# A change to a kernel

A Trainium2 kernel in raw Bass. Each change is traced through the code before it is run; then its result is given, and at the end why.

## The inputs

From the reference program:

~~~python
D_MODEL = 1024
BATCH = 1
SEQ = 1024
DEPTH = 1
CHUNK = 64
Q_BLOCK = 128
HEAD_DIM = 64
DA_HEADS = 4
DA_VDIM = 2 * HEAD_DIM
DA_QK_WIDTH = DA_HEADS * 2 * HEAD_DIM
DA_WIDTH = DA_HEADS * DA_VDIM
SB_HEADS = 8
SB_WIDTH = SB_HEADS * HEAD_DIM
MIX_WIDTH = DA_WIDTH + SB_WIDTH
IN_WIDTH = 2 * DA_QK_WIDTH + DA_WIDTH + 3 * SB_WIDTH
ROPE_THETA = 500000.0
ROPE_DIM = HEAD_DIM // 4
PEER_HEADS = 8
PEER_QDIM = 256
PEER_HALF = PEER_QDIM // 2
N_KEYS = 128
N_EXPERTS = N_KEYS * N_KEYS
PEER_TOPK = 16
PEER_TOKEN_BLOCK = 128
EPS = 1e-6
kernel_name = "hybrid_diffattn_stickbreaking_peer"
_drawn_inputs = setup_inputs
def setup_inputs(seed: int = 0) -> dict:
    key = jax.random.key(seed)
    ks = jax.random.split(key, 12)
    f32 = jnp.float32
    nrm = lambda k, shp, sc: jax.random.normal(k, shp, f32) * sc
    return {
        "x": nrm(ks[0], (BATCH, SEQ, D_MODEL), 1.0),
        "norm1_g": 1.0 + nrm(ks[1], (DEPTH, D_MODEL), 0.02),
        "w_in": nrm(ks[2], (DEPTH, D_MODEL, IN_WIDTH), D_MODEL ** -0.5),
        "da_qk_norm_g": 1.0 + nrm(ks[3], (DEPTH, 2, HEAD_DIM), 0.02),
        "da_lambda": nrm(ks[4], (DEPTH, 4, HEAD_DIM), 0.1),
        "da_subln_g": 1.0 + nrm(ks[5], (DEPTH, DA_VDIM), 0.02),
        "w_out": nrm(ks[6], (DEPTH, MIX_WIDTH, D_MODEL), MIX_WIDTH ** -0.5),
        "norm2_g": 1.0 + nrm(ks[7], (DEPTH, D_MODEL), 0.02),
        "peer_wq": nrm(ks[8], (DEPTH, D_MODEL, PEER_HEADS * PEER_QDIM), D_MODEL ** -0.5),
        "peer_keys": nrm(ks[9], (DEPTH, PEER_HEADS, 2, N_KEYS, PEER_HALF), PEER_HALF ** -0.5),
        "peer_u": nrm(ks[10], (DEPTH, N_EXPERTS, D_MODEL), D_MODEL ** -0.5),
        "peer_v": nrm(ks[11], (DEPTH, N_EXPERTS, D_MODEL), PEER_HEADS ** -0.5),
    }
def setup_inputs(seed=0):
    import zlib
    import numpy as np
    out = dict(_drawn_inputs(seed))
    spreads = {}
    factors = {'da_lambda': 126.824, 'da_subln_g': 2.898, 'norm2_g': 4.259}
    for name, (base, spread) in spreads.items():
        noise = np.random.default_rng([zlib.crc32(name.encode()), seed]).standard_normal(out[name].shape)
        drawn = base * np.exp(spread * noise) if base else spread * noise
        out[name] = __import__('jax').numpy.asarray(drawn.astype(out[name].dtype))
    for name, factor in factors.items():
        out[name] = (out[name] * factor).astype(out[name].dtype)
    return out
~~~

## The kernel

This version passes the check below. Parts that the changes do not touch are left out, as marked.

~~~python
import concourse.bass as bass
from concourse import mybir
from contextlib import ExitStack
F = mybir.dt.float32
R = mybir.dt.float32r
U32 = mybir.dt.uint32
ACT = mybir.ActivationFunctionType
ALU = mybir.AluOpType
AX = mybir.AxisListType
P = 128
T = 1024
D = 1024
C = D // P
TB = T // P
HALF = 512
PEER_HEADS = 8
K = 16
NK = 128
PICKS = PEER_HEADS * K
GB = 2
TD = T - GB * P
LOW = -3.0e38
EPS = 1e-6
def project(nc, a_hi, a_lo, ident, cos_d, sin_d, x_d, norm_g_d, w_d, qk_g_d, q_hi_d, q_lo_d, k_hi_d, k_lo_d,
            v_d, mask_raw, mask, unit, lam, sub_g, mask_da_d, mask_sb_d, lam_d, sub_g_d, first_pair, pair_in):
    G = 6
    ITEMS = 8
    HD = 64
    NH = HALF // HD
    ROT = HD // 4 // 2
    with ExitStack() as c:
        def sb(name, shape, dt=F):
            return c.enter_context(nc.sbuf_tensor(name, shape, dt))
        def sem(name):
            return c.enter_context(nc.semaphore(name))
        qk = sb("qk", [P, 2, TB, HALF])
        w_raw = sb("w_raw", [P, C, HALF])
        w_hi = sb("w_hi", [P, 2, C, HALF], R)
        w_lo = sb("w_lo", [P, 2, C, HALF], R)
        x = qk[:, 1].rearrange("p (r h) n -> p r (h n)", h=2)
        gain = sb("gain", [P, D])
        qk_gain = sb("qk_gain", [P, 2, HD])
        cos = sb("cos", [P, TB, ROT])
        sin = sb("sin", [P, TB, ROT])
        spare = sb("spare", [P, 4, TB // 2 * NH * ROT])
        sq = sb("sq", [P, 2, HALF])
        st = gain.rearrange("p (s n) -> p s n", s=2)
        st_hi = sb("st_hi", [P, 2, HALF], R)
        st_lo = sb("st_lo", [P, 2, HALF], R)
        ss = sb("ss", [P, TB])
        rstd = sb("rstd", [P, TB])
        qk_ss = sb("qk_ss", [P, 2, TB, NH])
        qk_rstd = sb("qk_rstd", [P, 2, TB, NH])
        neg_half = sb("neg_half", [P, TB * NH])
        tr_ps = c.enter_context(nc.psum_tensor("tr_ps", [P, 2, C, P], F))
        pr_ps = c.enter_context(nc.psum_tensor("pr_ps", [P, 4, HALF], F))
        x_in = [sem(f"x_in{n}") for n in range(4)]
        small_in = sem("small_in1")
        later_in = sem("later_in1")
        w_in = sem("w_in")
        const_ok = sem("const_ok")
        ss_ok = sem("ss_ok")
        var_ok = sem("x_var_ok")
        rstd_ok = sem("x_rstd_ok")
        xs_ok = sem("xs_ok")
        tr_ok = sem("tr_ok")
        hi_ok = sem("a_hi_ok1")
        lo_ok = sem("a_lo_ok1")
        w_hi_ok = sem("w_hi_ok")
        w_lo_ok = sem("w_lo_ok")
        pr_ok = sem("pr_ok")
        copied = sem("copied")
        sq_ok = sem("qk_sq_ok")
        qss_ok = sem("qss_ok")
        qvar_ok = sem("qvar_ok")
        qrstd_ok = sem("qrstd_ok")
        scaled = sem("scaled")
        gained = sem("gained")
        rot_mul = sem("rot_mul")
        rot_ok = sem("rot_ok")
        qt_ok = sem("qt_ok")
        st_ok = sem("st_ok")
        st_lo_ok = sem("st_lo_ok")
# ... lines 84 to 97 stand in the diff
                if tb >= 4:
                    sp.wait_ge(tr_ok, tb - 3)
                sp.dma_start(x[:, tb % 4], x_d[tb * P:(tb + 1) * P, :]).then_inc(x_in[tb % 4], 16)
            def load_w(g):
                if g:
                    sp.wait_ge(w_lo_ok, 4 * g)
                sp.dma_start(w_raw[:, :, :], w_d[:, g * HALF:(g + 1) * HALF]
                             .rearrange("(c p) n -> p c n", p=P)).then_inc(w_in, 16)
            def store(n):
                what, k = stores[n]
                m = kind_index(n)
                sp.wait_ge(st_ok, n + 1)
                if what[0] == "v":
                    cols = slice(0, HALF) if what == "va" else slice(HALF, D)
                    sp.dma_start(v_d[k * P:(k + 1) * P, cols], st[:, m % 2]).then_inc(v_out[m % 2], 16)
                    return
                cols = slice((k % 2) * HALF, (k % 2) * HALF + HALF)
                pair = k // 2 + (4 if what[1] == "b" else 0)
                hi_d, lo_d = (q_hi_d, q_lo_d) if what[0] == "q" else (k_hi_d, k_lo_d)
                sp.dma_start(hi_d[pair][:, cols], st_hi[:, m % 2].bitcast(F)).then_inc(qk_out[m % 2], 16)
                sp.wait_ge(st_lo_ok, m + 1)
                sp.dma_start(lo_d[pair][:, cols], st_lo[:, m % 2].bitcast(F)).then_inc(qk_out[m % 2], 16)
            load_x(0)
            sp.dma_start(gain[:, :], norm_g_d.unsqueeze(0).to_broadcast([P, D])).then_inc(small_in, 16)
            sp.dma_start(qk_gain[:, :, :], qk_g_d.unsqueeze(0).to_broadcast([P, 2, HD])).then_inc(small_in, 16)
            sp.dma_start(cos[:, :, :], cos_d.rearrange("(b p) r -> p b r", p=P)).then_inc(small_in, 16)
            sp.dma_start(sin[:, :, :], sin_d.rearrange("(b p) r -> p b r", p=P)).then_inc(small_in, 16)
            for tb in range(1, 4):
                load_x(tb)
            load_w(0)
            for tb in range(4, TB):
                load_x(tb)
            sp.dma_start(mask_raw[:, 0], mask_da_d).then_inc(later_in, 16)
            sp.dma_start(mask_raw[:, 1], mask_sb_d).then_inc(later_in, 16)
            sp.dma_start(lam[:, :, :], lam_d.unsqueeze(0).to_broadcast([P, 4, HD])).then_inc(later_in, 16)
            sp.dma_start(sub_g[:, :], sub_g_d.unsqueeze(0).to_broadcast([P, P])).then_inc(later_in, 16)
# ... lines 134 to 147 stand in the diff
                sp.wait_ge(v_out[n], 16 * ITEMS)
                sp.wait_ge(qk_out[n], 32 * 2 * ITEMS)
        @block.gpsimd
        def _(pool):
            pool.memset(neg_half[:, :], -0.5).then_inc(const_ok, 1)
            pool.wait_ge(const_ok, 1)
            def split_low(g, part):
                s = slice(2 * part, 2 * part + 2)
                pool.wait_ge(w_hi_ok, 4 * g + part + 1)
                pool.tensor_tensor(w_lo[:, g % 2, s], w_raw[:, s], w_hi[:, g % 2, s].bitcast(F),
                                   ALU.subtract).then_inc(w_lo_ok, 1)
            for tb in range(TB):
# ... lines 160 to 167 stand in the diff
                        split_low(g + 1, part)
                if g < 2:
                    pool.wait_ge(qvar_ok, g + 1)
                    pool.tensor_tensor(qk_rstd[:, g].rearrange("p b h -> p (b h)"),
                                       qk_ss[:, g].rearrange("p b h -> p (b h)"), neg_half[:, :],
                                       ALU.pow).then_inc(qrstd_ok, 1)
        @block.scalar
        def _(act):
            def split_high(g, part):
                s = slice(2 * part, 2 * part + 2)
                act.wait_ge(w_in, 16 * (g + 1))
                if g >= 2:
                    act.wait_ge(pr_ok, ITEMS * (g - 1))
                act.activation(w_hi[:, g % 2, s], w_raw[:, s], ACT.Copy).then_inc(w_hi_ok, 1)
            def take_block(tb):
                act.wait_ge(tr_ok, tb + 1)
                act.activation(a_hi[:, :, tb * P:(tb + 1) * P], tr_ps[:, tb % 2], ACT.Copy).then_inc(hi_ok, 1)
            def out_slot(n):
                m = kind_index(n)
                is_v = stores[n][0][0] == "v"
                if m >= 2:
                    act.wait_ge((v_out if is_v else qk_out)[m % 2], (16 if is_v else 32) * (m // 2))
                return (st if is_v else st_hi)[:, m % 2]
            for tb in range(TB + 1):
                if tb < TB:
                    act.wait_ge(x_in[tb % 4], 16 * (tb // 4 + 1))
                    if tb:
                        act.wait_ge(ss_ok, tb)
                    act.activation(spare[:, :, :].rearrange("p a b -> p (a b)"), x[:, tb % 4], ACT.Square,
# ... lines 197 to 204 stand in the diff
                    n = ITEMS * g + k
                    if g < 2:
                        act.wait_ge(pr_ok, n + 1)
                        act.activation(qk[:, g, k], pr_ps[:, n % 4], ACT.Copy)
                        if n >= 2:
                            act.wait_ge(qss_ok, n - 1)
                        act.activation(sq[:, n % 2], pr_ps[:, n % 4], ACT.Square).then_inc(copied, 1)
                    else:
                        slot = out_slot(stored)
                        act.wait_ge(pr_ok, n + 1)
                        act.activation(slot, pr_ps[:, n % 4], ACT.Copy,
                                       scale=HD ** -0.5 if g == 3 else 1.0).then_inc(st_ok, 1)
# ... lines 217 to 229 stand in the diff
            def low(tb):
                dve.wait_ge(hi_ok, tb + 1)
                s = slice(tb * P, (tb + 1) * P)
                dve.tensor_tensor(a_lo[:, :, s], tr_ps[:, tb % 2], a_hi[:, :, s].bitcast(F),
                                  ALU.subtract).then_inc(lo_ok, 1)
            def mean_square(tb):
                dve.wait_ge(ss_ok, tb + 1)
                dve.tensor_scalar(ss[:, tb:tb + 1], ss[:, tb:tb + 1], 1.0 / D, EPS, ALU.mult,
                                  ALU.add).then_inc(var_ok, 1)
            dve.wait_ge(small_in, 64)
            mean_square(0)
            for tb in range(TB + 1):
                if tb < TB:
                    dve.wait_ge(rstd_ok, tb + 1)
                    dve.scalar_tensor_tensor(out=x[:, tb % 4], in0=x[:, tb % 4], scalar=rstd[:, tb:tb + 1],
                                             in1=gain[:, :], op0=ALU.mult, op1=ALU.mult).then_inc(xs_ok, 1)
                if tb + 1 < TB:
# ... lines 247 to 252 stand in the diff
                m = kind_index(n)
                if what[1] == "a":
                    src = tr_ps[:, k // 2 % 2, 4 * (k % 2):4 * (k % 2) + 4].rearrange("p a b -> p (a b)")
                else:
                    src = pr_ps[:, k % 4]
                dve.wait_ge(st_ok, n + 1)
# ... lines 259 to 267 stand in the diff
                    dve.wait_ge(copied, n + 1)
                    dve.tensor_reduce(qk_ss[:, g, k], sq[:, n % 2].rearrange("p (h d) -> p h d", d=HD), AX.X,
# ... lines 270 to 277 stand in the diff
                                  .to_broadcast([P, TB * NH, HD]), ALU.mult).then_inc(scaled, 1)
                dve.wait_ge(scaled, g + 1)
                dve.tensor_tensor(flat, flat, qk_gain[:, g].unsqueeze(1).to_broadcast([P, TB * NH, HD]),
                                  ALU.mult).then_inc(gained, 1)
                dve.wait_ge(gained, g + 1)
                for part in range(2):
                    m = 2 * g + part
                    bs = slice(4 * part, 4 * part + 4)
                    q = qk[:, g, bs].rearrange(heads, d=HD)
                    q1, q2 = q[:, :, :, 0:ROT], q[:, :, :, ROT:2 * ROT]
                    co = cos[:, bs].unsqueeze(2).to_broadcast([P, 4, NH, ROT])
                    si = sin[:, bs].unsqueeze(2).to_broadcast([P, 4, NH, ROT])
                    t = [spare[:, n].rearrange("p (b h r) -> p b h r", b=4, h=NH) for n in range(4)]
                    if m:
                        dve.wait_ge(rot_ok, m)
                    dve.tensor_tensor(t[0], q1, co, ALU.mult)
                    dve.tensor_tensor(t[1], q2, si, ALU.mult)
                    dve.tensor_tensor(t[2], q2, co, ALU.mult)
                    dve.tensor_tensor(t[3], q1, si, ALU.mult).then_inc(rot_mul, 1)
# ... lines 297 to 311 stand in the diff
                for ch in range(C):
                    last = pe.transpose(tr_ps[:, tb % 2, ch], x[:, tb % 4, ch * P:(ch + 1) * P], ident[:, :])
                last.then_inc(tr_ok, 1)
            def item(g, k):
                n = ITEMS * g + k
                if 4 <= n < 4 + 2 * ITEMS:
                    pe.wait_ge(copied, n - 3)
# ... lines 319 to 325 stand in the diff
                    cols = slice(k // 2 * P, k // 2 * P + P)
                    passes = [(w[:, s, ch, cols], a[:, ch, wide]) for ch in range(C)
                              for w, a in ((w_hi, a_hi), (w_hi, a_lo), (w_lo, a_hi))]
                else:
                    rows = slice(k * P, (k + 1) * P)
                    passes = [(a[:, ch, rows], w[:, s, ch]) for ch in range(C)
                              for a, w in ((a_hi, w_hi), (a_lo, w_hi), (a_hi, w_lo))]
# ... lines 333 to 354 stand in the diff
        with ExitStack() as first:
            def sb(name, shape, dt=F):
                return first.enter_context(nc.sbuf_tensor(name, shape, dt))
            self.gain = sb("gain3", [P, D])
            self.w_raw = sb("w_raw3", [P, C, HALF])
            self.xs = sb("xs", [P, 2, D])
            self.keysT = sb("keysT", [P, 2 * PEER_HEADS, NK])
            self.w_hi = sb("w_hi3", [P, 2, C, HALF], R)
            self.w_lo = sb("w_lo3", [P, 2, C, HALF], R)
            self.h = sb("h", [P, TB, D])
            self.key_top = self.h[:, 0].rearrange("p (b n k) -> p b n k", b=4, k=K)
            self.key_ix = self.h[:, 1].bitcast(U32).rearrange("p (b n k) -> p b n k", b=4, k=K)
        def sb(name, shape, dt=F):
            return c.enter_context(nc.sbuf_tensor(name, shape, dt))
        self.u_raw = sb("u_raw", [P, C, P])
        self.u_hi, self.u_lo = [], []
        for n in range(2):
            self.u_hi.append(sb(f"u_hi{n}", [P, C, P], R))
            self.u_lo.append(sb(f"u_lo{n}", [P, C, P], R))
        self.row_hot = sb("row_hot", [P, 2, 8, NK])
        self.col_gate = sb("col_gate", [P, 2, 8, NK])
        self.hid = sb("hid", [P, 2, TD])
        self.best = sb("best", [P, PEER_HEADS, K])
        self.pick = sb("pick", [P, PEER_HEADS, K], U32)
        self.share = sb("share", [P, PEER_HEADS, K])
        self.col_t = sb("col_t", [P, P])
        self.score = sb("score", [P, 2 * PEER_HEADS, NK])
        self.found = sb("found", [P, GB, D])
        self.stage = sb("stage", [P, 2, NK, 64])
        self.top = sb("top", [P, PEER_HEADS, 2, K])
        self.top_ix = sb("top_ix", [P, PEER_HEADS, 2, K], U32)
        self.top_ixf = sb("top_ixf", [P, PEER_HEADS, 2, K])
        self.pick_part = sb("pick_part", [P, 2, PEER_HEADS, K], U32)
        self.expert = sb("expert", [P, 2, PEER_HEADS, K])
        self.row_t = sb("row_t", [P, P])
        self.g_t = sb("g_t", [P, P])
        self.pick_u = sb("pick_u", [P, GB, PICKS], U32)
        self.pick_share = sb("pick_share", [P, GB, PICKS])
        self.u_in = sem("u_in")
        self.u_hi_ok = sem("u_hi_ok")
        self.u_lo_ok = sem("u_lo_ok")
        self.q_ok = sem("q_ok")
        self.top_ok = sem("top_ok3")
        self.sc_out = sem("sc_out")
def route(nc, block, sem, m, a_hi, a_lo, x_first, ident, x_d, w_out_d, norm_g_d, wq_d, keysT_d, h_d, uT_d, score_d):
    G = 6
    ITEMS = 8
    KEYS = 2 * PEER_HEADS
    with ExitStack() as c:
        def sb(name, shape, dt=F):
            return c.enter_context(nc.sbuf_tensor(name, shape, dt))
        w_raw, w_hi, w_lo, h, xs, gain, keysT = m.w_raw, m.w_hi, m.w_lo, m.h, m.xs, m.gain, m.keysT
        qT = xs[:, 0].rearrange("p (s n) -> p s n", s=2)
        rest = xs[:, 1, 0:HALF].rearrange("p (b n) -> p b n", b=4)
        sc = xs[:, 1, HALF:D].rearrange("p (b n) -> p b n", b=4)
        top, top_ix = m.key_top, m.key_ix
        tick = sb("tick3", [P, 4])
        ss = sb("ss3", [P, TB])
        rstd = sb("rstd3", [P, TB])
        neg_half = sb("neg_half3", [P, 1])
        pr_ps = m.banks[:, 0:4]
        tr_ps = m.banks[:, 4:6].rearrange("p b (c n) -> p (b c) n", c=C // 2)
        sc_ps = m.banks[:, 6:8].rearrange("p s (b n) -> p s b n", b=4)
        x_in = sem("x_in3")
        small_in = sem("small_in3")
        first_in = [sem(f"first_in3{n}") for n in range(4)]
        first_hi = sem("first_hi3")
        first_lo = [sem(f"first_lo3{n}") for n in range(4)]
        w_in = sem("w_in3")
        w_hi_ok = sem("w_hi_ok3")
        w_lo_ok = sem("w_lo_ok3")
        u_in, u_hi_ok, u_lo_ok = m.u_in, m.u_hi_ok, m.u_lo_ok
        const_ok = sem("const_ok3")
        pr_ok = sem("pr_ok3")
        added = sem("h_added")
        h_out = sem("h_out")
        ss_ok = sem("ss_ok3")
        var_ok = sem("var_ok3")
        rstd_ok = sem("rstd_ok3")
        xs_ok = sem("xs_ok3")
        tr_ok = sem("tr_ok3")
        hi_ok = sem("hi_ok3")
        lo_ok = sem("lo_ok3")
# ... lines 438 to 445 left out
        SCORED = 4 * ITEMS
        @block.sync
        def _(sp):
            def load_w(g):
# ... lines 450 to 453 left out
                else:
                    sp.wait_ge(w_lo_ok, 4 * (g - 1))
                sp.dma_start(w_raw[:, :, :], src.rearrange("(c p) n -> p c n", p=P)).then_inc(w_in, 16)
            def load_u(j):
                sp.dma_start(m.u_raw[:, :, :], uT_d[j]).then_inc(u_in, 16)
            for part in range(4):
                s = slice(2 * part, 2 * part + 2)
                sp.dma_start(w_raw[:, s], w_out_d[2 * part * P:(2 * part + 2) * P, 0:HALF]
# ... lines 462 to 471 left out
            for n in range(SCORED):
                if n == ITEMS:
                    load_w(4)
                if n == 2 * ITEMS:
                    load_w(5)
                if n == 3 * ITEMS:
# ... lines 478 to 488 left out
        def _(pool):
            pool.memset(neg_half[:, :], -0.5).then_inc(const_ok, 1)
            pool.wait_ge(const_ok, 1)
            def split_low(g):
                for part in range(4):
                    s = slice(2 * part, 2 * part + 2)
                    pool.wait_ge(w_hi_ok, g)
                    pool.tensor_tensor(w_lo[:, g % 2, s], w_raw[:, s], w_hi[:, g % 2, s].bitcast(F),
                                       ALU.subtract).then_inc(w_lo_ok, 1)
            for part in (0, 2):
                s = slice(2 * part, 2 * part + 2)
                pool.wait_ge(first_hi, part + 1)
                pool.tensor_tensor(w_lo[:, 0, s], w_raw[:, s], w_hi[:, 0, s].bitcast(F),
                                   ALU.subtract).then_inc(first_lo[part], 1)
            split_low(1)
            for tb in range(TB):
# ... lines 505 to 507 left out
                if tb == 2:
                    split_low(2)
            for g in range(3, G):
                split_low(g)
            pool.wait_ge(u_hi_ok, 1)
            pool.tensor_tensor(m.u_lo[0][:, :, :], m.u_raw[:, :, :], m.u_hi[0][:, :, :].bitcast(F), ALU.subtract).then_inc(u_lo_ok, 1)
        @block.scalar
        def _(act):
            def split_high(g):
                act.wait_ge(w_in, 16 * g)
                if g >= 2:
                    act.wait_ge(pr_ok, ITEMS * (g - 1))
                act.activation(w_hi[:, g % 2], w_raw[:, :, :], ACT.Copy).then_inc(w_hi_ok, 1)
# ... lines 521 to 526 left out
            def take_block(tb):
                act.wait_ge(tr_ok, tb + 1)
                act.activation(a_hi[:, :, tb * P:(tb + 1) * P], tr_ps[:, :, :], ACT.Copy).then_inc(hi_ok, 1)
            for part in range(4):
                s = slice(2 * part, 2 * part + 2)
                act.wait_ge(first_in[part], 16)
                act.activation(w_hi[:, 0, s], w_raw[:, s], ACT.Copy).then_inc(first_hi, 1)
            split_high(1)
            for tb in range(TB + 2):
                if tb < TB:
                    squares(tb)
                if tb == 1:
                    split_high(2)
                if tb >= 2:
                    take_block(tb - 2)
            for n in range(SCORED):
                act.wait_ge(pr_ok, 2 * ITEMS + n + 1)
# ... lines 544 to 546 left out
                if n % ITEMS == 1 and n // ITEMS < 3:
                    split_high(3 + n // ITEMS)
                if n == SCORED - 4:
                    act.wait_ge(u_in, 16)
                    act.wait_ge(w_lo_ok, 4 * (G - 1))
                    act.activation(m.u_hi[0][:, :, :], m.u_raw[:, :, :], ACT.Copy).then_inc(u_hi_ok, 1)
        @block.vector
        def _(dve):
            def add(g, tb):
                n = ITEMS * g + tb
# ... lines 557 to 563 left out
            def scale(tb):
# ... lines 565 to 568 left out
            def low(tb):
                dve.wait_ge(hi_ok, tb + 1)
                s = slice(tb * P, (tb + 1) * P)
                dve.tensor_tensor(a_lo[:, :, s], tr_ps[:, :, :], a_hi[:, :, s].bitcast(F),
                                  ALU.subtract).then_inc(lo_ok, 1)
            for part in (1, 3):
                s = slice(2 * part, 2 * part + 2)
                dve.wait_ge(first_hi, part + 1)
                dve.tensor_tensor(w_lo[:, 0, s], w_raw[:, s], w_hi[:, 0, s].bitcast(F),
                                  ALU.subtract).then_inc(first_lo[part], 1)
# ... lines 579 to 582 left out
            for tb in range(TB + 2):
                if tb < TB:
                    add(1, tb)
                if 1 <= tb <= TB:
                    mean(tb - 1)
                    scale(tb - 1)
# ... lines 589 to 624 left out
        def _(pe):
            def out_item(g, tb):
                n = ITEMS * g + tb
# ... lines 628 to 630 left out
                passes = [(a[:, ch, rows], w[:, g % 2, ch]) for ch in range(C)
                          for a, w in ((a_hi, w_hi), (a_lo, w_hi), (a_hi, w_lo))]
# ... lines 633 to 637 left out
            def turn(tb):
                pe.wait_ge(xs_ok, tb + 1)
                if tb >= 1:
                    pe.wait_ge(lo_ok, tb)
                for ch in range(C):
                    src = x_first[:, tb] if tb < GB else xs[:, tb % 2]
                    last = pe.transpose(tr_ps[:, ch], src[:, ch * P:(ch + 1) * P], ident[:, :])
                last.then_inc(tr_ok, 1)
            def query_item(n):
                g, k = 2 + n // ITEMS, n % ITEMS
# ... lines 648 to 651 left out
                passes = [(w[:, g % 2, ch, cols], a[:, ch, wide]) for ch in range(C)
                          for w, a in ((w_hi, a_hi), (w_hi, a_lo), (w_lo, a_hi))]
# ... lines 654 to 664 left out
            for g in range(2):
                if g:
                    pe.wait_ge(w_lo_ok, 4)
# ... lines 668 to 673 left out
            pe.wait_ge(lo_ok, TB)
            for n in range(SCORED + 1):
                if n < SCORED:
                    if n % ITEMS == 0:
                        pe.wait_ge(w_lo_ok, 4 * (2 + n // ITEMS))
# ... lines 679 to 681 left out
def hidden(nc, block, sem, m, x_hi, x_lo, x_first, iota, iota16, ident, uT_d, u_d, score_d, hid_d, gate_d,
# ... lines 683 to 695 left out
    with ExitStack() as c:
        def sb(name, shape, dt=F):
            return c.enter_context(nc.sbuf_tensor(name, shape, dt))
# ... lines 699 to 742 left out
        def _(sp):
# ... lines 744 to 755 left out
            def body(tb, phase, ahead, last):
                for s in range(SLOTS):
# ... lines 758 to 771 left out
                    elif s < PARTS and phase > GB:
# ... lines 773 to 785 left out
        def _(act):
# ... lines 787 to 789 left out
            def round_u(j, s, first):
                act.wait_ge(u_in, 16 * (j + 1))
                if not first:
                    act.wait_ge(hid_mm, j - 1)
                act.activation(u_hi[s][:, :, :], u_raw[:, :, :], ACT.Copy).then_inc(u_hi_ok, 1)
            def scale_columns(j, s):
                act.wait_ge(hot_ok, j - NO_GATES + 1)
                for i in range(TOK):
                    t = s * TOK + i
                    last = act.activation(col_gate[:, s % 2, i], col_gate[:, s % 2, i], ACT.Copy,
                                          scale=g_t[:, t:t + 1])
# ... lines 801 to 835 left out
        def _(pool):
            def low_u(j, s):
                pool.wait_ge(u_hi_ok, j + 1)
                pool.tensor_tensor(u_lo[s % 2][:, :, :], u_raw[:, :, :], u_hi[s % 2][:, :, :].bitcast(F),
                                   ALU.subtract).then_inc(u_lo_ok, 1)
# ... lines 841 to 871 left out
        def _(dve):
# ... lines 873 to 945 left out
            def pairs_second(tb):
# ... lines 947 to 951 left out
                dve.tensor_tensor(share[:, :, :], best[:, :, :],
                                  best[:, :, 0:1].to_broadcast([P, H, K]), ALU.subtract).then_inc(ranked, 1)
# ... lines 954 to 988 left out
            def read_tables(tb, first):
                dve.wait_ge(turned, tb - GB + 1)
                if not first:
# ... lines 992 to 1058 left out
            def body(tb, phase, last):
# ... lines 1060 to 1077 left out
                elif not last:
# ... lines 1079 to 1094 left out
        def _(pe):
            def turn(tb):
                pe.wait_ge(looked, LOOKS * (tb + 1))
                for n, src in enumerate((expert[:, 0], expert[:, 1], share[:, :, :])):
                    last = pe.transpose(turn_ps[:, n], src.rearrange("p h k -> p (h k)"), ident[:, :])
# ... lines 1100 to 1133 left out
def load_pair(sp, n, buffers, q_hi_d, q_lo_d, k_hi_d, k_lo_d, loaded):
    HD = 64
    q_both, k_hi, k_lo = buffers
    for part in range(2):
        rows = slice(part * HD, part * HD + HD)
        for half, q_d in enumerate((q_hi_d, q_lo_d)):
            here = slice(half * HD, half * HD + HD)
            sp.dma_start(q_both[here, part].bitcast(F), q_d[n][rows]).then_inc(loaded, 16)
            sp.dma_start(k_hi[here, part].bitcast(F), k_hi_d[n][rows]).then_inc(loaded, 16)
            sp.dma_start(k_lo[here, part].bitcast(F), k_lo_d[n][rows]).then_inc(loaded, 16)
def attend(nc, ident, mask, unit, lam, sub_g, mix_hi, mix_lo, q_hi_d, q_lo_d, k_hi_d, k_lo_d,
           v_d, first_pair, pair_in):
    HEADS_A = 4
    HEADS_B = 8
    HD = 64
# ... lines 1149 to 1161 left out
    with ExitStack() as c:
        def sb(name, shape, dt=F):
            return c.enter_context(nc.sbuf_tensor(name, shape, dt))
        def sem(name):
            return c.enter_context(nc.semaphore(name))
# ... lines 1167 to 1185 left out
        lam_prod = sb("lam_prod", [P, 2, HD])
# ... lines 1187 to 1189 left out
        s_ps = c.enter_context(nc.psum_tensor("s_ps", [P, 2, T], F))
        wT_ps = c.enter_context(nc.psum_tensor("wT_ps", [P, 2, PER, P], F))
        o_ps = c.enter_context(nc.psum_tensor("o_ps", [P, HALF], F))
        oT_ps = c.enter_context(nc.psum_tensor("oT_ps", [P, HALF], F))
# ... lines 1194 to 1214 left out
        lo_ok = sem("lo_ok")
# ... lines 1216 to 1265 left out
        def _(act):
# ... lines 1267 to 1302 left out
            def breaks(n):
# ... lines 1304 to 1308 left out
                act.activation(soft[:, n % 2, w], z_ps(n)[:, w], ACT.Sigmoid, scale=-1.0).then_inc(left_ok, 1)
# ... lines 1310 to 1323 left out
            def mix_high_b(k):
                h, half = k // 2, k % 2
                rows = slice((h % 2) * HD, (h % 2) * HD + HD)
# ... lines 1327 to 1337 left out
        def _(dve):
# ... lines 1339 to 1383 left out
            def mix_low(h, half):
                s = slice(half * HALF, (half + 1) * HALF)
                dve.wait_ge(hi_ok, 2 * h + half + 1)
                dve.tensor_tensor(mix_lo[:, h, s], oT_ps[:, :], mix_hi[:, h, s].bitcast(F),
                                  ALU.subtract).then_inc(lo_ok, 1)
# ... lines 1389 to 1394 left out
            dve.tensor_tensor(neg_lam[:, :], lam_exp[:, 1:2], lam_exp[:, 0:1], ALU.subtract).then_inc(lam_ok, 1)
# ... lines 1396 to 1431 left out
            def mix_low_b(k):
                h, half = k // 2, k % 2
                rows = slice((h % 2) * HD, (h % 2) * HD + HD)
                s = slice(half * HALF, (half + 1) * HALF)
                dve.wait_ge(hib_ok, k + 1)
                dve.tensor_tensor(mix_lo[rows, 4 + h // 2, s], o_half(k)[rows, :],
                                  mix_hi[rows, 4 + h // 2, s].bitcast(F), ALU.subtract).then_inc(lob_ok, 1)
# ... lines 1439 to 1444 left out
        def _(pe):
# ... lines 1446 to 1466 left out
            def turn(us, u, w, taken, done):
                h, i = us[u]
                for n, blocks in enumerate(pieces(i)):
# ... lines 1470 to 1472 left out
                    for k, b in enumerate(blocks):
                        last = pe.transpose(wT_ps[:, at % 2, k], w[:, b * P:(b + 1) * P], ident[:, :])
# ... lines 1475 to 1486 left out
            def turn_head(h, half):
                pe.wait_ge(on_ok, 2 * h + 2)
                if h or half:
                    pe.wait_ge(lo_ok, 2 * h + half)
                for k in range(4):
                    last = pe.transpose(oT_ps[:, k * P:(k + 1) * P], o[:, h % 2, 4 * half + k], ident[:, :])
# ... lines 1493 to 1508 left out
            def scores_b(n):
                h, i = units_b[n]
                pair = HEADS_A + h // 2
                if i == 0 and h % 2 == 0:
                    pe.wait_ge(qk_in[pair % 2], LOADED * (pair // 2 + 1))
                if h or i >= 4:
                    pe.wait_ge(take_ok, n - z_before(i) + 1)
                scores(z_ps(n), 2 * (pair % 2) + h % 2, i, 1).then_inc(z_ok, 1)
# ... lines 1517 to 1530 left out
            pe.wait_ge(lo_ok, 2 * HEADS_A)
# ... lines 1532 to 1543 left out
def weigh(nc, v_d, hid_d, gate_d, h_d, pick_v, pick_act, out_d):
# ... lines 1545 to 1553 left out
    with ExitStack() as c:
        def sb(name, shape, dt=F):
            return c.enter_context(nc.sbuf_tensor(name, shape, dt))
        def sem(name):
            return c.enter_context(nc.semaphore(name))
# ... lines 1559 to 1567 left out
        part = c.enter_context(nc.psum_tensor("part", [P, BANKS, D], F))
        first_sum = c.enter_context(nc.psum_tensor("first_sum", [P, GB, D], F))
# ... lines 1570 to 1633 left out
        def _(act):
            def high(g, s, first):
                for x in range(HALVES):
                    act.wait_ge(v_in, 16 * (HALVES * g + x + 1))
                    if not first:
# ... lines 1639 to 1648 left out
        def _(pool):
            def gather(k):
                for b in range(GB):
                    if k >= PICK:
                        pool.wait_ge(picked[b], k - PICK + 1)
                    elif k == PICK - 1:
# ... lines 1655 to 1658 left out
            for g in range(GROUPS):
                s = g % 2
                for x in range(HALVES):
                    q = HALVES * g + x
                    pool.wait_ge(v_hi_ok, q + 1)
                    pool.tensor_tensor(v_lo[:, s, half(x)], v_raw[:, :, :], v_hi[:, s, half(x)].bitcast(F),
                                       ALU.subtract).then_inc(v_lo_ok, 1)
# ... lines 1666 to 1668 left out
                    pool.tensor_tensor(a_lo[:, s, half(x)], act_in[:, x], a_hi[:, s, half(x)].bitcast(F),
                                       ALU.subtract).then_inc(a_lo_ok, 1)
# ... lines 1671 to 1673 left out
        def _(dve):
# ... lines 1675 to 1692 left out
            def group(g, left):
# ... lines 1694 to 1714 left out
            group(0, 2)
            group(1, 2)
            with dve.Fori(1, TURNS - 1) as p:
                group(2 * p, 2)
                group(2 * p + 1, 2)
            group(GROUPS - 2, 1)
            group(GROUPS - 1, 0)
# ... lines 1722 to 1725 left out
        def _(pe):
            def group(g, s, first):
                for n in range(DENSE):
                    if not (first and n < BANKS):
# ... lines 1730 to 1741 left out
            group(0, 0, True)
            group(1, 1, False)
            with pe.Fori(1, TURNS) as p:
                group(2 * p, 0, False)
                group(2 * p + 1, 1, False)
# ... lines 1747 to 1755 left out
def layer(nc, x, norm1_g, w_in, qk_norm_g, lam, subln_g, w_out, norm2_g, wq, keysT, uT, u, v, ident_d, iota_d,
          mask_da_d, mask_sb_d, cos_d, sin_d, out):
    def dram(name, shape):
        return nc.dram_tensor(name, shape, F, kind="Internal").ap()
# ... lines 1760 to 1768 left out
    with ExitStack() as outer:
        pick_v = outer.enter_context(nc.sbuf_tensor("pick_v", [P, GB, PICKS], U32))
        pick_act = outer.enter_context(nc.sbuf_tensor("pick_act", [P, GB, PICKS], F))
        with ExitStack() as c:
            def sb(name, shape, dt=F):
                return c.enter_context(nc.sbuf_tensor(name, shape, dt))
            side_hi = sb("side_hi", [P, C, T], R)
            side_lo = sb("side_lo", [P, C, T], R)
            ident = sb("ident", [P, P])
            iota = sb("iota", [P, NK])
            load_constants(nc, [(ident, ident_d), (iota, iota_d)])
            with ExitStack() as near:
                def small(name, shape, dt=F):
                    return near.enter_context(nc.sbuf_tensor(name, shape, dt))
# ... lines 1783 to 1788 left out
                with ExitStack() as pair:
                    first_pair = tuple(pair.enter_context(nc.sbuf_tensor(name, [P, 2, T], R))
                                       for name in ("q_both0", "k_hi0", "k_lo0"))
                project(nc, side_hi, side_lo, ident, cos_d, sin_d, x, norm1_g, w_in, qk_norm_g, q_hi_d, q_lo_d,
                        k_hi_d, k_lo_d, val_d, mask_raw, mask, unit, lam_all, sub_g, mask_da_d, mask_sb_d, lam,
                        subln_g, first_pair, pair_in)
                attend(nc, ident, mask, unit, lam_all, sub_g, side_hi, side_lo, q_hi_d, q_lo_d,
                       k_hi_d, k_lo_d, val_d, first_pair, pair_in)
            x_first = sb("x_first", [P, GB, D])
            def sem(name):
                return c.enter_context(nc.semaphore(name))
            m = Shared(nc, c, sem)
            with nc.Block() as block:
                route(nc, block, sem, m, side_hi, side_lo, x_first, ident, x, w_out, norm2_g, wq, keysT, h_d, uT,
                      score_d)
                hidden(nc, block, sem, m, side_hi, side_lo, x_first, iota, iota[:, 0:K], ident, uT, u, score_d, hid_d,
                       gate_d, pick_v, pick_act)
        weigh(nc, v, hid_d, gate_d, h_d, pick_v, pick_act, out)
def kernel(x, norm1_g, w_in, da_qk_norm_g, da_lambda, da_subln_g, w_out, norm2_g, peer_wq, peer_keys,
# ... lines 1808 to 1817 left out
    arrays = {
# ... lines 1819 to 1831 left out
        "ident": np.eye(P, dtype=np.float32),
# ... lines 1833 to 1844 left out
    out = nc.dram_tensor("out_0", (T, D), F, kind="ExternalOutput").ap()
# ... lines 1846 to 1848 left out
~~~

## The check

Each version is built for the chip and then run in the instruction-level simulator with its race detector on. The run must end, and the outputs must be finite and agree with the reference within bounds. A version can fail by a data race, a semaphore race, a deadlock, NaN or inf, wrong values, a read of memory that it has not written, or a refusal by the build. The simulator fills memory that was never written with NaN and refuses most reads of bytes that still belong to an earlier tile.

## Change 1, to the kernel above

~~~diff
--- before.py
+++ after.py
@@ -84,14 +84,16 @@
         v_out = [sem("v_out0"), sem("v_out1")]
         qk_out = [sem("qk_out0"), sem("qk_out1")]
         block = c.enter_context(nc.Block())
-        stores = ([("qa", k) for k in range(ITEMS)] + [("va", k) for k in range(ITEMS)]
-                  + [("ka", k) for k in range(ITEMS)] + [("qb", k) for k in range(ITEMS)]
-                  + [("kb", k) for k in range(ITEMS)] + [("vb", k) for k in range(ITEMS)])
+        stores = [(what, 2 * pair + half) for group in (("va", "qa"), ("qb", "ka")) for pair in range(4)
+                  for what in group for half in range(2)]
+        stores += [(what, k) for what in ("kb", "vb") for k in range(ITEMS)]
         def stores_until(n):
             g, k = n // ITEMS, n % ITEMS
             return stores.index(({2: "va", 3: "qb", 4: "kb", 5: "vb"}[g], k)) + 1
         def kind_index(n):
             return sum((w[0] == "v") == (stores[n][0][0] == "v") for w, _ in stores[:n])
+        def lows_until(what, k):
+            return kind_index(stores.index((what, k))) + 1
         @block.sync
         def _(sp):
             def load_x(tb):
@@ -134,14 +136,14 @@
             for g in range(1, 4):
                 load_w(g)
             for n in range(len(stores)):
-                if n == 2 * ITEMS:
+                if n == ITEMS + 4:
                     load_w(4)
-                if n == 3 * ITEMS + 5:
+                if n == 3 * ITEMS + 4:
                     load_w(5)
                 if n == 4 * ITEMS:
                     sp.wait_ge(qt_ok, 8)
                     for slot in range(2):
-                        sp.wait_ge(qk_out[slot], 32 * 5)
+                        sp.wait_ge(qk_out[slot], 32 * (lows_until("ka", 1) // 2))
                     load_pair(sp, 0, first_pair, q_hi_d, q_lo_d, k_hi_d, k_lo_d, pair_in)
                 store(n)
             for n in range(2):
@@ -160,8 +162,8 @@
                 pool.wait_ge(var_ok, tb + 1)
                 pool.tensor_tensor(rstd[:, tb:tb + 1], ss[:, tb:tb + 1], neg_half[:, 0:1],
                                    ALU.pow).then_inc(rstd_ok, 1)
-                if tb >= 4:
-                    split_low(0, tb - 4)
+                if tb in (3, 4):
+                    split_low(0, 2 * (tb - 3))
             for g in range(G):
                 if g + 1 < G:
                     for part in range(4):
@@ -197,8 +199,9 @@
                                    accum_out=ss[:, tb:tb + 1]).then_inc(ss_ok, 1)
                 if tb >= 1:
                     take_block(tb - 1)
-                if 4 <= tb < TB:
-                    split_high(0, tb - 4)
+                if tb in (3, 4):
+                    for part in range(2):
+                        split_high(0, 2 * (tb - 3) + part)
             stored = 0
             for g in range(G):
                 for k in range(ITEMS):
@@ -217,13 +220,13 @@
                         stored += 1
                     if 1 <= k < 5 and g + 1 < G:
                         split_high(g + 1, k - 1)
-                if g in (1, 2):
-                    for pair in range(4):
+                    if g in (2, 3) and k % 2:
+                        pair = k // 2
                         for half in range(2):
                             slot = out_slot(stored)
-                            act.wait_ge(qt_ok, 4 * (g - 1) + pair + 1)
+                            act.wait_ge(qt_ok, 4 * (g - 2) + pair + 1)
                             act.activation(slot, tr_ps[:, pair % 2, 4 * half:4 * half + 4], ACT.Copy,
-                                           scale=HD ** -0.5 if g == 1 else 1.0).then_inc(st_ok, 1)
+                                           scale=HD ** -0.5 if g == 2 else 1.0).then_inc(st_ok, 1)
                             stored += 1
         @block.vector
         def _(dve):
@@ -247,6 +250,11 @@
                     mean_square(tb + 1)
                 if tb >= 1:
                     low(tb - 1)
+                if tb in (4, 5):
+                    part = 2 * (tb - 4) + 1
+                    dve.wait_ge(w_hi_ok, part + 1)
+                    dve.tensor_tensor(w_lo[:, 0, 2 * part:2 * part + 2], w_raw[:, 2 * part:2 * part + 2],
+                                      w_hi[:, 0, 2 * part:2 * part + 2].bitcast(F), ALU.subtract).then_inc(w_lo_ok, 1)
             heads = "p b (h d) -> p b h d"
             def store_low(n):
                 what, k = stores[n]
@@ -259,9 +267,10 @@
                 dve.scalar_tensor_tensor(out=st_lo[:, m % 2], in0=src, scalar=HD ** -0.5 if what[0] == "q" else 1.0,
                                          in1=st_hi[:, m % 2].bitcast(F), op0=ALU.mult,
                                          op1=ALU.subtract).then_inc(st_lo_ok, 1)
-            def store_lows(what):
-                for k in range(ITEMS):
-                    store_low(stores.index((what, k)))
+            def store_lows(first, last):
+                for n in range(first, last):
+                    if stores[n][0][0] != "v":
+                        store_low(n)
             for g in range(2):
                 for k in range(ITEMS):
                     n = ITEMS * g + k
@@ -270,8 +279,6 @@
                                       ALU.add).then_inc(qss_ok, 1)
                 dve.wait_ge(qss_ok, ITEMS * (g + 1))
                 dve.tensor_scalar(qk_ss[:, g], qk_ss[:, g], 1.0 / HD, EPS, ALU.mult, ALU.add).then_inc(qvar_ok, 1)
-                if g == 1:
-                    store_lows("qa")
                 dve.wait_ge(qrstd_ok, g + 1)
                 flat = qk[:, g].rearrange("p b (h d) -> p (b h) d", d=HD)
                 dve.tensor_tensor(flat, flat, qk_rstd[:, g].rearrange("p b h -> p (b h)").unsqueeze(2)
@@ -297,15 +304,14 @@
                     dve.wait_ge(rot_mul, m + 1)
                     dve.tensor_tensor(q1, t[0], t[1], ALU.subtract)
                     dve.tensor_tensor(q2, t[2], t[3], ALU.add).then_inc(rot_ok, 1)
-            store_lows("ka")
+            store_lows(0, 2 * ITEMS)
             dve.wait_ge(later_in, 64)
             dve.tensor_copy(unit[:, :], ident[:, :])
             dve.tensor_copy(mask[:, :, :], mask_raw[:, :, :])
-            for what in ("qb", "kb"):
-                store_lows(what)
+            store_lows(2 * ITEMS, len(stores))
         @block.tensor
         def _(pe):
-            for tb in range(TB):
+            def turn_x(tb):
                 pe.wait_ge(xs_ok, tb + 1)
                 if tb >= 2:
                     pe.wait_ge(lo_ok, tb - 1)
@@ -319,7 +325,7 @@
                 if n >= 4 + 2 * ITEMS:
                     pe.wait_ge(st_ok, stores_until(n - 4))
                     if (n - 4) // ITEMS in (3, 4):
-                        pe.wait_ge(st_lo_ok, n - 4 - ITEMS + 1)
+                        pe.wait_ge(st_lo_ok, lows_until("qb" if (n - 4) // ITEMS == 3 else "kb", (n - 4) % ITEMS))
                 s = g % 2
                 if g in (3, 4):
                     wide = slice((k % 2) * HALF, (k % 2) * HALF + HALF)
@@ -333,22 +339,32 @@
                 for m, (l, r) in enumerate(passes):
                     last = pe.matmul(pr_ps[:, n % 4], l, r, start=m == 0, stop=m == len(passes) - 1)
                 last.then_inc(pr_ok, 1)
+            def turn_heads(which, pair):
+                pe.wait_ge(rot_ok, 2 * which + 2)
+                if pair >= 2:
+                    pe.wait_ge(st_lo_ok, lows_until("ka" if which else "qa", 2 * (pair - 2) + 1))
+                elif which:
+                    pe.wait_ge(st_lo_ok, lows_until("qa", 2 * (pair + 2) + 1))
+                for tb in range(TB):
+                    last = pe.transpose(tr_ps[:, pair % 2, tb],
+                                        qk[:, which, tb, pair * P:(pair + 1) * P], ident[:, :])
+                last.then_inc(qt_ok, 1)
+            for tb in range(TB):
+                turn_x(tb)
+                if tb == 4:
+                    pe.wait_ge(w_lo_ok, 4)
+                if tb >= 4:
+                    pe.wait_ge(lo_ok, tb - 3)
+                    item(0, tb - 4)
             for g in range(G):
-                pe.wait_ge(w_lo_ok, 4 * (g + 1))
-                for k in range(ITEMS):
+                if g:
+                    pe.wait_ge(w_lo_ok, 4 * (g + 1))
+                for k in range(4 if g == 0 else 0, ITEMS):
                     if g == 0:
                         pe.wait_ge(lo_ok, k + 1)
                     item(g, k)
-                if g in (1, 2):
-                    pe.wait_ge(rot_ok, 2 * g)
-                    for pair in range(4):
-                        n = 4 * (g - 1) + pair
-                        if pair >= 2 or g == 2:
-                            pe.wait_ge(st_lo_ok, ITEMS * (g - 1) + 2 * (pair - 1))
-                        for tb in range(TB):
-                            last = pe.transpose(tr_ps[:, pair % 2, tb],
-                                                qk[:, g - 1, tb, pair * P:(pair + 1) * P], ident[:, :])
-                        last.then_inc(qt_ok, 1)
+                    if g in (2, 3) and k % 2:
+                        turn_heads(g - 2, k // 2)
 class Shared:
     def __init__(self, nc, c, sem):
         self.banks = c.enter_context(nc.psum_tensor("banks", [P, 8, HALF], F))
~~~

### Trace

1. Hunks in order.
   - `stores` becomes interleaved (va/qa, then qb/ka, then kb, vb), and `lows_until` is added.
   - SP: `load_w(4)` moves to n=12 and `load_w(5)` to n=28. The `qk_out` threshold before `load_pair` is recomputed.
   - Pool: `split_low(0, ...)` covers parts 0 and 2 only, at tb 3 and 4.
   - ACT: `split_high(0, ...)` runs two parts each at tb 3 and 4. Head copies from `tr_ps` come after odd k of g=2 and g=3.
   - DVE: parts 1 and 3 of `w_lo[:, 0]` are computed at tb 4 and 5. `store_lows` takes a range, and the qa lows come after both rotations.
   - PE: `st_lo_ok` thresholds are recomputed, and `turn_x` and `turn_heads` are added. Items (0,0..3) follow turns 4..7, and head turns follow odd k of g=2 and g=3.

2. Do ACT's emissions match the list? The list starts va0, va1, qa0, qa1, va2, va3, qa2, qa3 and so on, which is 16 entries. Then come qb0, qb1, ka0, ka1 and so on to 31, kb 32..39 and vb 40..47. ACT at g=2 emits va0, va1, then after k=1 pair 0 in two halves. At g=3 it emits qb0, qb1, ka0, ka1. The scale is HD**-0.5 for qa (`g == 2`) and qb (`if g == 3`), and 1.0 for ka. The order and values agree.

3. Non-v indices m: qa 0..7, qb0,1 = 8,9, ka0,1 = 10,11, qb2 = 12, ka2,3 = 14,15, qb4 = 16, ka6,7 = 22,23, kb 24..31. Per slot there are 16 non-v stores of 32, so 512 = `32 * 2 * ITEMS`. There are 8 v stores of 16, so 128. The final waits still match.

4. Can `st_lo[m % 2]` be overwritten while its DMA reads it? `store_low` waits `st_ok, n + 1`. ACT gave that increment only after `out_slot` waited `qk_out` at 32*(m//2), and that count includes both DMAs of m-2. The chain closes it. `qk_out` also cannot be filled by a later store, because store m is issued only after m-2 is complete.

5. Is `load_pair` early? `lows_until("ka", 1)` = 12, so each slot waits for 192, meaning six stores each, m 0..11. These cover qa0,1 and ka0,1 of DRAM pair 0. `first_pair` was allocated and released before `project`, so it probably lies over the start of `qk`. `qt_ok` at 8 means all eight head turns have read `qk`. By n=32 every ka store has been issued.

6. Group 0 of the w split, `w_lo_ok` now incremented by two engines. Can a wait be met by different increments? The first waits are SP `load_w(1)` for 4 and PE for 4. Increment 5 comes from `split_low(1, 0)`, which waits `w_hi_ok` 5. That needs ACT to see `w_in` 32, which needs `load_w(1)`, itself behind `w_lo_ok` 4. So exactly the two Pool and two DVE increments make 4, and all are required; no wait uses 1..3. From 5 on only Pool increments. DVE's read of `w_raw` follows `w_hi_ok` part+1, which ACT raised after `w_in`. The operands are SBUF float32 and float32r.

7. Startup deadlock check.
   - ACT tb=3 squares block 3, then `take_block(2)`. That needs `tr_ok` 3, from PE with `xs_ok` 3 and `lo_ok` 1. It then splits parts 0 and 1 on `w_in` 16; `load_w(0)` precedes any blocked `load_x`.
   - Pool tb=3 gives `rstd_ok` 4 before waiting `w_hi_ok` 1. Pool tb=4 gives 5 and then waits for 3.
   - DVE tb=4: `mean_square(5)` needs ACT tb=5's square, and ACT tb=4 waits on nothing from Pool's split. DVE then does part 1.
   - PE does turn 4 and then waits `w_lo_ok` 4, which needs DVE's part 3 at tb=5. Before it, DVE needs `rstd_ok` 6, `ss_ok` 7 and `hi_ok` 5. ACT's square 6 needs x block 6, behind `tr_ok` 3. `hi_ok` 5 needs `tr_ok` 5, which turn 4 has already supplied. No cycle.
   - Item(0,0) waits `lo_ok` 1 and item(0,3) waits 4. Turn 5 needs `xs_ok` 6 and `lo_ok` 4. Free.

8. Banks at startup: `tr_ps` holds four banks and `pr_ps` four. Items 0..3 fill `pr_ps` 0..3 with nobody else there. Item 4 waits `copied` 1, given after both of ACT's reads. Does item output reach `x`? ACT writes `qk[:, 0]` at g=0, while `x` is `qk[:, 1]`. The write of `qk[:, 1, 0]` waits `pr_ok` 9, which follows all `turn_x` on PE. The Trainium skill's TensorE page says MATMULs complete in program order, so that holds.

9. `turn_heads` reuse of `tr_ps`. Pairs 0,1 of which=0 follow item(0,7)'s `lo_ok` 8, so the x blocks are drained. Pair 2 waits for 2 (qa1), pair 3 for 4. For which=1, pair 0 waits for qa5 = 6, pair 1 for qa7 = 8, pair 2 for ka1 = 12 and pair 3 for ka3 = 16. Each is the last low on the same half. The low follows `st_ok`, so ACT's read is covered. `rot_ok` 2 or 4 orders the source, and DVE no longer touches `qk[:, 0]` after 2.

10. `pr_ps` reuse. n=16..19 wait `copied` 13..16. n=20 waits `st_ok` 1 (va0), n=22 waits 5 (va2), n=24 waits 9 (va4). n=28 waits `st_ok` 17 and `st_lo_ok` 9 (qb0), n=30 waits 21 and 13, n=32 waits low 17 (qb4), n=36 waits 33 and 25 (kb0). n=44 waits 41. All name the occupant of bank n % 4.

11. Cycle search in the middle. ACT at g=2, k=1 does `split_high(3, 0)`, needing `w_in` 64; SP issues that before any store, behind `w_lo_ok` 12. Pool reaches it from ACT's g=1 splits. ACT then waits `qt_ok` 1, and PE gives it after item(2,1) with `rot_ok` 2. PE turn(0,2) waits low 2. DVE gets there after rotation g=1, which needs `copied` 16 and `qrstd_ok` 2; Pool supplies the latter after `split_low(2)`. Neither needs g=2 of ACT.

12. SP n=12 waits `w_lo_ok` 16, from `split_high(3, 3)` at g=2, k=4, after nine stores whose slots SP has served. ACT at g=3, k=1 needs `w_in` 80, and stores 0..11 do not depend on it. SP n=28 waits 20, from g=3, k=4 (25 stores). ACT g=4, k=1 needs `w_in` 96 after stores below 28. `w_raw` is free in both cases. Turn(1,2) at g=3, k=5 waits 12. DVE passes `later_in` 64, whose DMAs were issued before any store, and its lows follow m order. No cycle.

13. ACT reads one half of `tr_ps` while DVE reads the other. Each half is 4*128*4 = 2048 bytes, its own bank, and DVE waits `st_ok` for its own half. `gain`/`st`: the first write to `st` follows `pr_ok` 17, long after the last scaling by `gain`.

14. Weighing: no fault was found. The riskiest access is the split of `w_lo[:, 0]` between Pool and DVE under one semaphore. It is closed by PE's `wait_ge(w_lo_ok, 4)` and by the same wait in `load_w(1)`, which need all four increments. A remaining doubt is how strictly the detector treats two incrementing engines. The forecast is a pass.

Verdict before the run: it passes the check (chance of passing: 86 in 100).

### Result

The version passed the check. It also gave the right result on a Trainium2 chip.

## Why change 1 passed

A near version deadlocked:

~~~text
DeadlockException: Deadlock detected!
simulate(): machine quiescent with 43 timeline(s) still parked — deadlock:
  core 0 I-305: parked on SemWait { wait: SyncWait { sync_type: semaphore, id: 117, ant_name: Some("w_hi_ok"), wait_mode: sem_ge_imm, wait_value: Some(4), wait_reg: None }, receive_overhead_ns: 35 }
  core 0 I-391: parked on SemWait { wait: SyncWait { sync_type: semaphore, id: 114, ant_name: Some("tr_ok"), wait_mode: sem_ge_imm, wait_value: Some(6), wait_reg: None }, receive_overhead_ns: 8 }
[cut]
~~~

From that version to this one:

~~~diff
--- before.py
+++ after.py
@@ -163,6 +163,6 @@
                 pool.tensor_tensor(rstd[:, tb:tb + 1], ss[:, tb:tb + 1], neg_half[:, 0:1],
                                    ALU.pow).then_inc(rstd_ok, 1)
-                if 3 <= tb < 7:
-                    split_low(0, tb - 3)
+                if tb in (3, 4):
+                    split_low(0, 2 * (tb - 3))
             for g in range(G):
                 if g + 1 < G:
@@ -200,6 +200,7 @@
                 if tb >= 1:
                     take_block(tb - 1)
-                if 3 <= tb < 7:
-                    split_high(0, tb - 3)
+                if tb in (3, 4):
+                    for part in range(2):
+                        split_high(0, 2 * (tb - 3) + part)
             stored = 0
             for g in range(G):
@@ -250,4 +251,9 @@
                 if tb >= 1:
                     low(tb - 1)
+                if tb in (4, 5):
+                    part = 2 * (tb - 4) + 1
+                    dve.wait_ge(w_hi_ok, part + 1)
+                    dve.tensor_tensor(w_lo[:, 0, 2 * part:2 * part + 2], w_raw[:, 2 * part:2 * part + 2],
+                                      w_hi[:, 0, 2 * part:2 * part + 2].bitcast(F), ALU.subtract).then_inc(w_lo_ok, 1)
             heads = "p b (h d) -> p b h d"
             def store_low(n):
@@ -332,6 +338,4 @@
                               for a, w in ((a_hi, w_hi), (a_lo, w_hi), (a_hi, w_lo))]
                 for m, (l, r) in enumerate(passes):
-                    if n == 0 and m % 6 == 0:
-                        pe.wait_ge(w_lo_ok, m // 6 + 1)
                     last = pe.matmul(pr_ps[:, n % 4], l, r, start=m == 0, stop=m == len(passes) - 1)
                 last.then_inc(pr_ok, 1)
@@ -348,4 +352,6 @@
             for tb in range(TB):
                 turn_x(tb)
+                if tb == 4:
+                    pe.wait_ge(w_lo_ok, 4)
                 if tb >= 4:
                     pe.wait_ge(lo_ok, tb - 3)
~~~

The fragile place is the start. PE runs `item(0, 0)` between `turn_x(4)` and `turn_x(5)`, and that item needs all four `w_lo` parts of group 0. Nothing that makes them may therefore need `tr_ok` 6.

Here ACT splits two parts each at `if tb in (3, 4)`, so `w_hi_ok` reaches 4 after `take_block(3)`, which needs only `tr_ok` 4. Pool makes parts 0 and 2. DVE makes parts 1 and 3, the latter after `low(4)`, which needs `hi_ok` 5 and so `tr_ok` 5; turn 4 has supplied it. `mean_square(6)` needs ACT's square of block 6, which stands before `take_block(5)`. PE's `pe.wait_ge(w_lo_ok, 4)` can then be met.

The near version split one part per trip in `3 <= tb < 7`. Part 3 came at tb 6, behind `take_block(5)`, which waits for `tr_ok` 6. Turn 5 gives that, but PE stood in `item(0, 0)`, whose last in-loop wait was `w_lo_ok` 4. The message prints both links: `w_hi_ok` with value 4 (Pool's `split_low(0, 3)`) and `tr_ok` with value 6 (ACT's `take_block(5)`). PE's own wait is in the cut part, so it is likely `w_lo_ok` 4. The rule, from the code: an engine's stream stops at an unmet wait, so its later increments never come.

The trace in hindsight. The forecast was right. Step 7 decided it: it followed ACT, Pool, DVE and PE around the loop and found that part 3 needs `hi_ok` 5, hence `tr_ok` 5, which turn 4 supplies. Step 14 ranked the shared `w_lo_ok` as the riskiest place, while the near run shows that the startup cycle of step 7 was the tighter one. Its doubt about a detector objecting to two incrementing engines is settled by the pass: both pairs of increments are needed for 4, as step 6 says. Step 5's "probably lies over the start of qk" was a guess about the allocator, but its `qt_ok` 8 wait holds as an order either way. The chip run gave the right result too.

To carry over. When matmuls are moved between the transposes of a startup loop, trace every operand part back through the other engines' loops and check that none sits behind a transpose that PE issues later.
